# A change to a kernel

A Trainium2 kernel in raw Bass. Each change is traced through the code before it is run; then its result is given, and at the end why.

## The inputs

From the reference program:

~~~python
D_MODEL = 1024
BATCH = 1
SEQ = 256
DEPTH = 1
D_POOL = D_MODEL // 2
POOL_WINDOWS = (2, 4, 8, 16)
N_POOL_GROUPS = len(POOL_WINDOWS)
POOL_GROUP_DIM = D_POOL // N_POOL_GROUPS
V_HEAD_DIM = 64
N_HEADS = (D_MODEL // 2) // V_HEAD_DIM
D_ATTN = N_HEADS * V_HEAD_DIM
D_MIX = D_POOL + D_ATTN
QK_NOPE_DIM = 64
QK_ROPE_DIM = 32
QK_DIM = QK_NOPE_DIM + QK_ROPE_DIM
Q_LORA_RANK = D_MODEL // 4
KV_LORA_RANK = D_MODEL // 8
ROPE_THETA = 10000.0
Q_BLOCK = 128
D_IN_PROJ = D_POOL + Q_LORA_RANK + KV_LORA_RANK + QK_ROPE_DIM
N_EXPERTS = 32
TOP_K = 4
D_EXPERT = D_MODEL
SWIGLU_ALPHA = 1.702
SWIGLU_LIMIT = 7.0
MOE_BLOCK = 128
RMS_EPS = 1e-6
HEAD_DIM = 64
N_HEADS_2 = D_MODEL // HEAD_DIM
ML_HEADS = N_HEADS_2 // 4
FOX_HEADS = (N_HEADS_2 - ML_HEADS) // 2
MOBA_HEADS = N_HEADS_2 - ML_HEADS - FOX_HEADS
FOX_W = FOX_HEADS * HEAD_DIM
ML_W = ML_HEADS * HEAD_DIM
MOBA_W = MOBA_HEADS * HEAD_DIM
ML_CHUNK = 64
ML_CONV = 4
MOBA_BLOCK = 256
MOBA_TOPK = 3
ALIBI_MAX = 8.0
def setup_inputs(seed=0):
    out = dict(first_inputs(seed))
    for name, value in second_inputs(seed + 1).items():
        if name != "x":
            out[name + "_2"] = value
    return out
def setup_inputs(seed=0):
    import zlib
    import numpy as np
    out = dict(_drawn_inputs(seed))
    spreads = {}
    factors = {'b_gate_up': 8.0,
     'b_down': 8.0,
     'b_ada_2': 5.238,
     'norm1_g_2': 8.0,
     'norm2_g_2': 8.0,
     'fox_f_bias_2': 8.0,
     'fox_q_g_2': 8.0,
     'fox_k_g_2': 8.0,
     'ml_conv_b_2': 64.0,
     'ml_i_bias_2': 64.0,
     'ml_f_bias_2': 8.0,
     'ml_h_g_2': 53.041,
     'moba_q_g_2': 8.0,
     'moba_k_g_2': 8.0}
    for name, (base, spread) in spreads.items():
        noise = np.random.default_rng([zlib.crc32(name.encode()), seed]).standard_normal(out[name].shape)
        drawn = base * np.exp(spread * noise) if base else spread * noise
        out[name] = __import__('jax').numpy.asarray(drawn.astype(out[name].dtype))
    for name, factor in factors.items():
        out[name] = (out[name] * factor).astype(out[name].dtype)
    return out
~~~

## The kernel

This version passes the check below. Parts that the changes do not touch are left out, as marked.

~~~python
from contextlib import ExitStack
import concourse.bass as bass
from concourse import mybir
F32 = mybir.dt.float32
BF16 = mybir.dt.bfloat16
I32 = mybir.dt.int32
ALU = mybir.AluOpType
ACT = mybir.ActivationFunctionType
AX = mybir.AxisListType
P = 128
D = 1024
T = 256
NT = T // P
KD = D // P
# ... lines 15 to 28 left out
EXPERTS, TOPK, FE = 32, 4, 1024
# ... lines 30 to 33 left out
HD = 64
FOX, ML, MOBA = 6, 4, 6
# ... lines 36 to 42 left out
SLOTS, SLOT = 12, 2048
CW = SLOT // KD
# ... lines 45 to 51 left out
                               + spans(C_MQ, C_MV) + list(range(-(-IN2 // IN2_W)))))
IN2_CHUNKS = [split(IN2, IN2_W)[i] for i in IN2_ORDER]
def in2_ready(lo, hi):
    return max(IN2_ORDER.index(i) for i in spans(lo, hi)) + 1
R_FOX, R_MOBA, R_CONV = in2_ready(C_FQ, C_FV), in2_ready(C_BQ, C_BV), in2_ready(C_MQ, C_MV)
R_GATES = max(in2_ready(C_FF, C_MQ), in2_ready(C_MI, C_MO))
# ... lines 58 to 71 stand in the diff
def ada_at(i):
    if i < ADA_FIRST:
# ... lines 74 to 80 stand in the diff
for _name, _n in (("c_2", 8), ("g_attn_norm", 8), ("g_q_a", 2), ("g_kv_a", 1), ("pool_scale", 4), ("b_pool", 4),
                  ("g_out_pool", 4), ("norm1_g_2", 8), ("norm2_g_2", 8), ("g_ffn_norm", 8), ("g_out_attn", 4), ("ml_conv_w_2", 16), ("ml_conv_b_2", 4), ("ml_h_g_2", 2),
                  ("fox_q_g_2", 1), ("fox_k_g_2", 1), ("moba_q_g_2", 1), ("moba_k_g_2", 1)):
    VEC_ROWS[_name] = (_at, _n)
    _at += _n
NVEC = _at
# ... lines 87 to 91 left out
for _name, _n in (("ident", P), ("ones", P), ("tri_inc", P), ("tri_exc", P), ("mask", P), ("iota", PASSES * P),
                  ("slope", NT * MOBA), ("bias_row", 16), ("inv", HALF), ("pass_expert", 96), ("pass_block", 96), ("pass_floor", 96),
                  ("pass_rank", 16), ("pick", EXPERTS + 1)):
# ... lines 95 to 101 left out
S_ATTN, S_LAT, S_MIX, S_FFN, S_FINAL, S_NORM1, S_HEADS, S_ML, S_NORM2 = range(9)
# ... lines 103 to 105 left out
diff_done diff_kept mixed_done pooled_kept pool_sq pool_sum pool_cols ada_kept mod_turned mod_cols
# ... lines 107 to 113 left out
moe_done x_summed x_squared z_ready r_ready x_scaled ff_ready ff_ln decay_ready cum_done cum_kept cumt_turned bias_rows conv_in conv_turned
# ... lines 115 to 127 left out
def two_blocks(nc, ins, consts, band, out):
    with ExitStack() as ctx:
# ... lines 130 to 133 left out
        ring = sb("ring", [P, SLOTS, SLOT])
        x_sb = sb("x_sb", [P, NT, D])
        rows = sb("rows", [P, NT, D])
        cols = sb("cols", [P, KD, T])
# ... lines 138 to 151 left out
        c_rep = sb("c_rep", [P, KD, 32])
        wide = sb("wide", [P, 1036])
        router = sb("router", [P, KD, EXPERTS])
# ... lines 155 to 164 left out
        rank = sb("rank", [P, NT, EXPERTS + 1])
        gates = sb("gates", [P, NT, EXPERTS + 1])
# ... lines 167 to 169 left out
        brouter = sb("brouter", [P, EXPERTS])
# ... lines 171 to 173 left out
        sig = {name: sem(name) for name in SIGNALS}
        landed = [sem(f"slot{i}_landed") for i in range(SLOTS)]
        chunk_used = sem("chunk_used")
# ... lines 177 to 205 left out
        xg = work[:, 640:1152].rearrange("p (k s) -> p k s", k=KD)
# ... lines 207 to 238 left out
        def slot(n):
            return ring[:, n % SLOTS, :]
# ... lines 241 to 244 left out
        def chunk_source(n):
# ... lines 246 to 249 left out
            if n < N_QB:
                a, w = IN1_CHUNKS[n - N_IN1]
                return ins["w_in"][0][:, a:a + w].rearrange("(k p) n -> p k n", p=P), KD, w
            if n == N_QB:
                return ins["w_q_b"][0].rearrange("(k p) n -> p k n", p=P), 2, HEADS * QK
            if n == N_KVB:
                return ins["w_kv_b"][0].rearrange("(k p) n -> p k n", p=P), 1, 1024
            if n < N_MOE:
                return by_rows(ins["w_out"][0], (n - N_OUT1) * 2 * P, D, 2), 2, D
            n_ = n
            if n_ < N_OUT2:
                a, w = IN2_CHUNKS[n_ - N_IN2]
                return ins["w_in_2"][0][:, a:a + w].rearrange("(k p) n -> p k n", p=P), KD, w
            if n_ < N_GU2:
                return by_rows(ins["w_out_2"][0], (n_ - N_OUT2) * 2 * P, D, 2), 2, D
            if n_ < N_DN2:
                j, up = divmod(n_ - N_GU2, 2)
                a = up * D_FF + j * CW
                return ins["w_gate_up_2"][0][:, a:a + CW].rearrange("(k p) n -> p k n", p=P), KD, CW
# ... lines 269 to 274 left out
        heads2 = [(h // 2, 3 + h // 2, HD * (h % 2), C_FV + HD * h, h) for h in range(FOX)]
        heads2 += [(12 + h // 2, 14 + h // 2, HD * (h % 2), C_MV + HD * h, SOFT + h) for h in range(ML)]
        heads2 += [(6 + h // 2, 9 + h // 2, HD * (h % 2), C_BV + HD * h, FOX + h) for h in range(MOBA)]
        ML_LO, ML_HI = FOX, FOX + ML
        GROUPS_OF = {1: [(0, HEADS)], 2: [(0, FOX), (ML_LO, ML_HI), (ML_HI, ML_HI + MOBA)]}
        OUT_AT = {0: 0, ML_LO: 384, ML_HI: 640}
        def attention_heads(block_no):
# ... lines 282 to 285 left out
            else:
                for i, (qt, kt_, base, v, row) in enumerate(heads2):
                    first = max(lo for lo, _ in GROUPS_OF[2] if lo <= i)
                    yield (HEADS + i, qk[base:base + HD, qt, :], qk[base:base + HD, kt_, :],
                           lambda kt, v=v: proj[:, kt, v:v + HD], row, ML_LO <= i < ML_HI, (i - first) * HD)
        def is_ml(g):
            return HEADS + ML_LO <= g < HEADS + ML_HI
# ... lines 293 to 299 left out
        ATT_SCALE = {1: float(QK) ** -0.5, 2: float(HD) ** -0.5}
        block = ctx.enter_context(nc.Block())
        @block.sync
        def _(sp):
            def load(n):
                src, k, w = chunk_source(n)
                if n >= SLOTS:
                    sp.wait_ge(chunk_used, n - SLOTS + 1)
                dst = slot(n)[:, 0:k * w].rearrange("p (k n) -> p k n", k=k)
                sp.dma_start(dst, src).then_inc(landed[n % SLOTS], 16)
            def load_small(dst, src, name, **kw):
                sp.dma_start(dst, src, **kw).then_inc(sig[name], 16)
# ... lines 312 to 320 left out
            for n in range(SLOTS):
# ... lines 322 to 338 left out
            for name, (at, n) in VEC_ROWS.items():
# ... lines 340 to 342 left out
                if name in ("fox_q_g_2", "fox_k_g_2", "moba_q_g_2", "moba_k_g_2"):
                    load_small(vec[at:at + 1, 0:HD], src, "vec2_in")
                    load_small(vec[at:at + 1, HD:P], src, "vec2_in")
# ... lines 346 to 348 left out
                    load_small(vec[at:at + n, :], src.rearrange("o (k p) -> (o k) p", p=P), "vec2_in")
            for n in range(SLOTS, N_MOE):
                load(n)
                if n == SLOTS:
                    for i in range(3):
                        load_small(bdown_f[32 * i:32 * i + 32, :], ins["b_down"][0], "bdown_in")
# ... lines 355 to 361 stand in the diff
                    load_small(bias14[:, 10:14], ins["ml_i_bias_2"][0].partition_broadcast(P), "bias14_in")
            with sp.Fori(0, EXPERTS) as e:
                for c in range(SLOTS):
                    s = (N_MOE + c) % SLOTS
                    sp.wait_ge(chunk_used, e * SLOTS + (N_MOE + c - SLOTS + 1))
                    if c < KD:
                        sp.dma_start(ring[:, s, :], gu_dram[bass.ds(e * KD + c, 1), :, :]
                                     .rearrange("o p n -> (o p) n")).then_inc(landed[s], 16)
                    else:
                        sp.dma_start(ring[:, s, :].rearrange("p (o k n) -> p o k n", o=1, k=2),
                                     dn_dram[bass.ds(e * 4 + (c - KD), 1), :, :, :]
                                     .rearrange("o p k n -> p o k n")).then_inc(landed[s], 16)
# ... lines 374 to 380 stand in the diff
                        for c in range(SLOTS):
                            if c < KD:
                                sp.dma_start(ring[:, c, :], gu_dram[bass.ds(e * KD + c, 1), :, :]
                                             .rearrange("o p n -> (o p) n")).then_inc(sig["o_loaded"], 16)
                            else:
                                sp.dma_start(ring[:, c, :].rearrange("p (o k n) -> p o k n", o=1, k=2),
                                             dn_dram[bass.ds(e * 4 + (c - KD), 1), :, :, :]
# ... lines 388 to 394 stand in the diff
        def _(pe):
            def need(n):
                pe.wait_ge(landed[n % SLOTS], 16 * (n // SLOTS + 1))
            turned = [0]
            def turn_rows(wait_rows, by_tile=True):
                for t in range(NT):
                    pe.wait_ge(sig["rows_ready"], wait_rows - (NT - 1 - t if by_tile else 0))
                    for k in range(KD):
# ... lines 403 to 415 left out
            def ada(i):
                g, k = ADA_CHUNKS[i]
                if i == 0:
                    pe.wait_ge(sig["c_ready"], 1)
                elif k == 0:
                    pe.wait_ge(sig["ada_kept"], g)
                n = ada_at(i)
                need(n)
                for j in range(4):
                    mm = pe.matmul(bank(7)[32 * j:32 * j + 32, :], c_rep[:, k, :], slot(n)[:, j * 512:(j + 1) * 512],
                                   start=(k == 0), stop=(k == KD - 1))
                mm.then_inc(chunk_used, 1)
            for i in range(ADA_FIRST):
                ada(i)
            def project(chunks, base_n, banks, first, between=None):
                for c, (a, w) in enumerate(chunks):
# ... lines 432 to 436 left out
                    for t in range(NT):
                        for k in range(KD):
                            mm = pe.matmul(bank(b)[:, t * w:(t + 1) * w], cols[:, k, t * P:(t + 1) * P],
                                           chunk(n)[:, k, :], start=(k == 0), stop=(k == KD - 1))
                    mm.then_inc(chunk_used, 1)
                    for other in (between or {}).get(c + 1, ()):
# ... lines 443 to 452 left out
            for i in range(ADA_FIRST, ADA_NEXT):
                ada(i)
# ... lines 455 to 461 left out
            mm.then_inc(chunk_used, 1)
            need(N_KVB)
            for t in range(NT):
                if t:
                    pe.wait_ge(sig["qkv_kept"], 2)
                for a in (0, 512):
                    mm = pe.matmul(bank(4 * t + a // 512), lat[:, 2, t * P:(t + 1) * P],
                                   chunk(N_KVB)[:, 0, a:a + 512], start=True, stop=True)
            mm.then_inc(chunk_used, 1)
# ... lines 471 to 490 left out
                mm = pe.matmul(bank(2 + g // 2)[:, (g % 2) * T:(g % 2 + 1) * T], wpool[:, g, :],
                               diff[:, g, :], start=True, stop=True)
            mm.then_inc(sig["mixed_done"], 1)
            pe.wait_ge(sig["k_roped"], 1)
            for b in range(4):
                pe.wait_ge(sig["q_cols"], b + 1)
# ... lines 497 to 504 stand in the diff
                for t in range(NT):
                    for g in range(GROUPS):
                        mm = pe.matmul(bank(6)[:, t:t + 1], pool_sq[:, g, t * P:(t + 1) * P], ones[:, 0:1],
                                       start=(g == 0), stop=(g == GROUPS - 1))
                mm.then_inc(sig["pool_sum"], 1)
            def scores(head):
# ... lines 511 to 527 left out
            def attention(block_no, extra=None, started=0):
                heads = list(attention_heads(block_no))
                n_heads = len(heads)
                for i in range(n_heads + 2):
                    if started <= i < n_heads:
                        scores(heads[i])
                        for other in (extra or {}).get(i, ()):
                            other()
                    if 0 < i <= n_heads:
                        g = heads[i - 1][0]
                        scores_used(pe, g)
                        if g >= 2:
                            pe.wait_ge(sig["pt_kept"], g - 1)
                        elif g == 0:
                            pe.wait_ge(sig["pooled_kept"], 1)
                        for b in range(3):
                            mm = pe.transpose(bank(2 + g % 2)[:, b * P:(b + 1) * P],
                                              probs[:, g % 2, b * P:(b + 1) * P], ident)
                        mm.then_inc(sig["probs_turned"], 1)
                    if i >= 2:
                        g, _, _, v, _, _, oc = heads[i - 2]
                        pe.wait_ge(sig["pt_kept"], g + 1)
                        if g and oc == 0:
                            pe.wait_ge(sig["o_free"], 1 + [lo for lo, _ in GROUPS_OF[2]].index(i - 2))
                        pe.matmul(bank(4)[:, oc:oc + HD], pt[:, g % 2, 0:P], v(0), start=True, stop=True)
                        pe.matmul(bank(5)[:, oc:oc + HD], pt[:, g % 2, P:2 * P], v(0), start=True, stop=False)
                        mm = pe.matmul(bank(5)[:, oc:oc + HD], pt[:, g % 2, 2 * P:3 * P], v(1),
                                       start=False, stop=True)
                        mm.then_inc(sig["pv_done"], 1)
# ... lines 557 to 564 stand in the diff
                                   chunk(base_n + c)[:, k % 2, h * 512:(h + 1) * 512],
                                   start=(k == 0), stop=(k == KD - 1))
                return mm
            def project_out_start(base_n, chunks=(0, 1)):
                for c in chunks:
                    need(base_n + c)
# ... lines 571 to 573 left out
                    mm.then_inc(chunk_used, 1)
            def project_out_end(base_n):
                need(base_n + 2)
                need(base_n + 3)
                for t, halves in PARTS:
                    for k in range(4, KD):
                        mm = out_columns(base_n, k // 2, k, t, halves)
                        if (t, halves) == PARTS[-1] and k % 2:
                            mm.then_inc(chunk_used, 1)
                        elif k == KD - 1:
                            mm.then_inc(sig["out_half"], 1)
            pe.wait_ge(sig["pool_cols"], 4)
            project_out_start(N_OUT1, (0,))
# ... lines 587 to 591 left out
            mm.then_inc(sig["att_turned"], 1)
            project_out_start(N_OUT1, (1,))
            pe.wait_ge(sig["att_cols"], 4)
            project_out_end(N_OUT1)
            def turn_mod(g, b):
                pe.wait_ge(sig["ada_kept"], g + 1)
# ... lines 598 to 611 stand in the diff
                for j in range(4):
# ... lines 613 to 621 stand in the diff
            mm.then_inc(sig["logits_done"], 1)
            pe.wait_ge(sig["routed"], 1)
            pe.matmul(bank(5)[:, 0:32], const("tri_exc"), chosen[:, 0, :], start=True, stop=True)
            pe.matmul(bank(5)[:, 32:64], ones, chosen[:, 0, :], start=True, stop=False)
            pe.matmul(bank(5)[:, 32:64], const("tri_exc"), chosen[:, 1, :], start=False, stop=True)
            pe.matmul(bank(5)[:, 64:96], ones, chosen[:, 0, :], start=True, stop=False)
# ... lines 628 to 634 left out
            def moe_gather(done):
                for k in range(KD):
# ... lines 637 to 640 left out
            def moe_gate_up(weights, used):
# ... lines 642 to 645 left out
                for k in range(KD):
                    w = weights(k)
                    for b in range(2):
                        for h in range(2):
                            mm = pe.matmul(bank(b)[CAP * h:CAP * (h + 1), :], xg[:, k, :],
                                           w[:, b * FE + h * 512:b * FE + (h + 1) * 512],
                                           start=False, stop=(k == KD - 1))
# ... lines 653 to 671 left out
                                           w[:, (f % 2) * D + h * 512:(f % 2) * D + (h + 1) * 512],
                                           start=False, stop=(f == 7))
                    used(mm, s)
            def moe_scatter(done, tiles=range(NT)):
                for t in tiles:
                    for h in range(2):
# ... lines 678 to 684 stand in the diff
            add_zero(5, start=True, stop=False)
            pe.wait_ge(sig["bias_split"], 2)
            with pe.Fori(0, EXPERTS) as e:
                def ring_w(first):
                    def get(i):
                        s = (N_MOE + first + i) % SLOTS
                        pe.wait_ge(landed[s], e * 16 + 16 * ((N_MOE + first + i) // SLOTS + 1))
# ... lines 692 to 695 left out
                moe_gate_up(ring_w(0), lambda mm, k: mm.then_inc(chunk_used, 1))
# ... lines 697 to 707 left out
                moe_down(ring_w(KD), lambda mm, s: mm.then_inc(chunk_used, 1))
            pe.wait_ge(sig["yb_ready"], EXPERTS + 1)
# ... lines 710 to 712 left out
            with pe.If(n_over > 0):
                with pe.Fori(0, OVER) as j:
                    with pe.If(j < n_over):
# ... lines 716 to 719 left out
                        pe.wait_ge(sig["o_loaded"], j * (16 * SLOTS) + 16 * SLOTS)
                        moe_gate_up(lambda k: ring[:, k, :],
                                    lambda mm, k: mm.then_inc(sig["o_gu"], 1) if k == KD - 1 else None)
                        pe.wait_ge(sig["o_act"], j + 1)
                        moe_turn_act(sig["o_act_turned"])
                        pe.wait_ge(sig["o_actt"], j + 1)
                        pe.wait_ge(sig["o_selt"], j + 1)
                        moe_down(lambda s: ring[:, KD + s, :],
                                 lambda mm, s: mm.then_inc(sig["o_down"], 1) if s == 3 else None)
                        pe.wait_ge(sig["o_yb"], j + 1)
# ... lines 730 to 735 stand in the diff
                pe.wait_ge(sig["heads_ready"], 2 if i < 3 else 4)
                if i >= 2:
                    pe.wait_ge(sig["heads_cols"], i - 1)
                for f in (2 * i, 2 * i + 1):
                    c = (C_FQ + f * P) if f < 6 else (C_BQ + (f - 6) * P)
                    for t in range(NT):
# ... lines 742 to 752 left out
                    mm = pe.transpose(bank(7)[0:48, t * P:(t + 1) * P], bias_p[:, t, :], ident)
                mm.then_inc(sig["cumt_turned"], 1)
            def turn_conv():
                pe.wait_ge(sig["proj_kept"], len(IN1_CHUNKS) + R_CONV)
                for f in range(4):
                    for t in range(NT):
# ... lines 759 to 765 stand in the diff
            between.setdefault(R_GATES + 1, []).append(sum_decay)
            between.setdefault(R_GATES + 2, []).append(turn_bias)
            between.setdefault(R_CONV + 1, []).append(turn_conv)
            def first_scores():
                pe.wait_ge(sig["heads_cols"], 6)
                for head in list(attention_heads(2))[:2]:
                    scores(head)
# ... lines 773 to 779 stand in the diff
                for i in halves:
                    j = j0 + i
                    mm = pe.matmul(bank(6 + i), ident[:, 32 * j:32 * j + 1].to_broadcast([P, P]), mod[:, g, :],
                                   start=True, stop=True)
                if halves[-1] == 1:
                    mm.then_inc(sig["bcast_done"], 1)
            spread(1, 0, 0, (0,))
            pe.wait_ge(sig["o_free"], 4)
            turn_rows(7, by_tile=False)
# ... lines 789 to 794 stand in the diff
            turn_rows(9)
            need_cols()
            for j in range(PAIRS + 1):
                if j < PAIRS:
                    if j >= 2:
                        pe.wait_ge(sig["h_ready"], j - 1)
                    if j == 1:
                        pe.wait_ge(sig["bcast_kept"], 2)
                    for up in range(2):
                        n = N_GU2 + 2 * j + up
                        need(n)
                        for t in range(NT):
                            for k in range(KD):
                                mm = pe.matmul(bank(4 + 2 * (j % 2) + up)[:, t * CW:(t + 1) * CW],
                                               cols[:, k, t * P:(t + 1) * P], chunk(n)[:, k, :],
                                               start=(k == 0), stop=(k == KD - 1))
                        mm.then_inc(chunk_used, 1)
# ... lines 812 to 828 left out
            for c in range(FT // 2 - 2):
# ... lines 830 to 833 left out
                mm.then_inc(chunk_used, 1)
            need(N_END - 2)
            need(N_END - 1)
            for t, halves in PARTS:
                for f in range(FT - 4, FT):
                    mm = down_columns(f, t, halves)
                    if (t, halves) == PARTS[-1] and f % 2:
                        mm.then_inc(chunk_used, 1)
# ... lines 842 to 844 left out
        def _(act):
# ... lines 846 to 851 left out
            def keep_cols(scale, shift=None):
                turned[0] += 1
                for k in range(4, KD):
# ... lines 855 to 861 left out
            do.tell(nc.scalar.activation(c_rep[:, :, :], vcol[:, a:a + KD].unsqueeze(2).to_broadcast([P, KD, 32]),
                                         ACT.Silu), "c_ready")
            keep_cols(lambda k: col("g_attn_norm", k))
            def keep_proj(dst, chunks, banks, base_n, between=None):
                for c, (a, w) in enumerate(chunks):
                    act.wait_ge(chunk_used, base_n + c + 1)
# ... lines 868 to 870 left out
                    for other in (between or {}).get(c + 1, ()):
# ... lines 872 to 877 left out
            act.wait_ge(chunk_used, N_QB + 1)
# ... lines 879 to 881 left out
            act.wait_ge(chunk_used, N_KVB + 1)
# ... lines 883 to 916 left out
            def attention(block_no, extra=None, started=0):
                heads = list(attention_heads(block_no))
                n_heads = len(heads)
                for i in range(n_heads + 1):
                    if started <= i < n_heads:
                        exps(i, heads[i])
                    if i:
                        g = heads[i - 1][0]
                        act.wait_ge(sig["probs_turned"], g + 1)
                        if g >= 2:
                            act.wait_ge(sig["pv_done"], g - 1)
                        do.tell(nc.scalar.copy(pt[:, g % 2, :], bank(2 + g % 2)[:, 0:384]), "pt_kept")
                    for other in (extra or {}).get(i, ()):
                        other()
            attention(1)
# ... lines 932 to 937 left out
            for t in range(NT):
                do.step(nc.scalar.activation(gexp[:, t, :], lg[:, t, 0:EXPERTS], ACT.Exp, bias=small[:, t:t + 1]))
# ... lines 940 to 953 left out
            with act.Fori(0, EXPERTS) as e:
# ... lines 955 to 961 left out
                act.wait_ge(chunk_used, e * SLOTS + (N_MOE + SLOTS))
# ... lines 963 to 977 left out
            for i in range(2 * NT):
                t = i % NT
                act.wait_ge(sig["x_summed" if i < NT else "z_ready"], t + 1)
# ... lines 981 to 1014 left out
            between = {R_FOX: [lambda: squares(0)], R_MOBA: [lambda: squares(1)]}
            for i in range(3):
                between.setdefault(R_FOX + 2 + i, []).append(lambda i=i: keep_soft(i))
                between.setdefault(R_MOBA + 2 + i, []).append(lambda i=i: keep_soft(3 + i))
            between.setdefault(R_GATES, []).append(log_sigmoid)
            between.setdefault(R_CONV + 1, []).append(keep_conv)
            for i, head in enumerate(list(attention_heads(2))[:2]):
                between[R_CONV + 1].append(lambda i=i, head=head: exps(i, head))
            keep_proj(proj, IN2_CHUNKS, (4, 5), N_IN2, between)
# ... lines 1024 to 1033 left out
            attention(2, {2: [lambda: conv_tanhs(0, 1)], 3: [lambda: conv_tanhs(2, 3)], ML_HI + 1: [ml_finish]}, started=2)
# ... lines 1035 to 1043 left out
            for j in range(PAIRS + 1):
                if j < PAIRS:
                    act.wait_ge(chunk_used, N_GU2 + 2 * j + 1)
# ... lines 1047 to 1061 left out
        def _(dve):
# ... lines 1063 to 1071 left out
            def rstd(request, n, first=0, width=None):
                at = slice(first, first + (width or STAT_W[request]))
                src, dst = stat(ms, request)[:, at], stat(rs, request)[:, at]
                do.step(v.tensor_scalar(src, src, 1.0 / n, EPS, ALU.mult, ALU.add))
                rsqrt(dst, src, rsqrt_tmp[:, 0:at.stop - at.start])
                return dst
            def norm_rows(request, t):
# ... lines 1079 to 1081 left out
                r_ = rstd(request, D, t, 1)
# ... lines 1083 to 1127 left out
            r_ = rstd(S_LAT, 1)
# ... lines 1129 to 1172 left out
            def square_pooled():
                do.tell(v.tensor_tensor(pool_sq, pooled, pooled, ALU.mult), "pool_sq")
            def keep_pooled():
# ... lines 1176 to 1178 left out
            def keep_pool_sums():
                dve.wait_ge(sig["pool_sum"], 1)
                do.step(v.tensor_copy(stat(ms, S_MIX)[:, 0:NT], bank(6)[:, 0:NT]))
            def keep_ada(g):
                dve.wait_ge(sig["bada_in"], 64)
                dve.wait_ge(chunk_used, ada_at(KD * g + KD - 1) + 1)
                do.tell(v.tensor_tensor(mod[:, g, :], bank(7), mod[:, g, :], ALU.add), "ada_kept")
            def row_max(i, head):
# ... lines 1187 to 1198 left out
                for t in range(NT):
                    a, w = (0, P) if t == 0 else (P, T)
                    ins_ = v.tensor_tensor_reduce(
                        out=probs[:, g % 2, a:a + w], in0=bank(g % 2)[:, a:a + w], in1=ml_e[:, a:a + w],
                        scale=0.25 * float(HD) ** -0.5, scalar=0.0, op0=ALU.mult, op1=ALU.add,
# ... lines 1204 to 1208 left out
            def group_end(lo, hi, last):
# ... lines 1210 to 1225 left out
                for t in range(NT):
                    ins_ = v.tensor_tensor(rows[:, t, at:at + n * HD].rearrange("p (h d) -> p h d", h=n),
                                           bank(4 + t)[:, 0:n * HD].rearrange("p (h d) -> p h d", h=n),
                                           den_all[:, lo:hi, t:t + 1].to_broadcast([P, n, HD]), ALU.mult)
# ... lines 1230 to 1233 left out
            def attention(block_no, extra=None, started=0):
                heads = list(attention_heads(block_no))
                for i, head in enumerate(heads):
                    if i >= started:
                        row_max(i, head)
                    for other in (extra or {}).get(i, ()):
                        other()
                    for lo, hi in GROUPS_OF[block_no]:
                        if i == hi + 1:
# ... lines 1243 to 1250 stand in the diff
                                               scalar=0.0, op0=ALU.mult, op1=ALU.add,
                                               accum_out=st[:, NT + t:NT + t + 1]))
            r_mix = rstd(S_MIX, 512)
            ratio = small[:, 120:120 + NT]
            do.step(v.reciprocal(ratio, r_mix[:, 0:NT]))
            do.step(v.tensor_tensor(ratio, ratio, r_mix[:, NT:2 * NT], ALU.mult))
            for t in range(NT):
                do.tell(v.tensor_scalar(att[:, t, :], att[:, t, :], ratio[:, t:t + 1], None, ALU.mult), "att_rows")
            def part_done(product, t, h, last_chunk):
                if (t, h) == (NT - 1, 1):
                    dve.wait_ge(chunk_used, last_chunk)
                elif (t, h) != (0, 1):
                    dve.wait_ge(sig["out_half"], 2 * product + 1 + t)
            for t in range(NT):
                for h in range(2):
                    part_done(0, t, h, N_OUT1 + 4)
# ... lines 1267 to 1269 left out
                norm_rows(S_FFN, t)
            def keep_mod(g, b):
                dve.wait_ge(sig["mod_turned"], g + 1)
                do.tell(v.tensor_copy(modc[:, 16 * g:16 * g + 16].rearrange("p (j q) -> p j q", j=4),
                                      bank(b).rearrange("p (q j r) -> p j q r", q=4, j=4)[:, :, :, 0]), "mod_cols")
            def norm_gain(i, at, name):
# ... lines 1276 to 1283 stand in the diff
            do.step(v.memset(gates[:, :, :], 0.0))
            dve.wait_ge(sig["parts_done"], 1)
            do.tell(v.tensor_copy(logit_parts, bank(4)[:, 0:T]), "parts_kept")
            dve.wait_ge(sig["logits_done"], 1)
            dve.wait_ge(sig["brouter_in"], 16)
            do.step(v.tensor_tensor(lg[:, :, 0:EXPERTS],
                                    bank(5)[:, 0:NT * EXPERTS].rearrange("p (t e) -> p t e", t=NT),
                                    brouter[:, :].unsqueeze(1).to_broadcast([P, NT, EXPERTS]), ALU.add))
            for t in range(NT):
                do.step(v.max(top[:, t, :], lg[:, t, :]))
                do.step(v.match_replace(out=lr[:, t, :], in_to_replace=top[:, t, :], in_values=lg[:, t, :],
                                        imm_value=-BIG))
# ... lines 1296 to 1302 stand in the diff
                do.step(v.scalar_tensor_tensor(out=gates[:, t, 0:EXPERTS], in0=gexp[:, t, :],
                                               scalar=small[:, 4 + t:5 + t], in1=chosen[:, t, :],
                                               op0=ALU.mult, op1=ALU.mult))
            dve.wait_ge(sig["ranks_done"], 1)
            counts = bank(5)[0:1, 64:96].unsqueeze(1).to_broadcast([1, 3, EXPERTS])
            flag, upto = small[0:1, 16:112], lr_row
# ... lines 1309 to 1312 left out
            do.step(v.tensor_scalar(rank[:, :, 0:EXPERTS], gexp, 1.0, None, ALU.subtract))
# ... lines 1314 to 1328 left out
            def keep_x(done):
                a = VEC_ROWS["g_ffn_norm"][0]
                v.tensor_tensor(xg, bank(2).rearrange("p (k s) -> p k s", k=KD),
                                vcol[:, a:a + KD].unsqueeze(2).to_broadcast([P, KD, CAP]), ALU.mult).then_inc(done, 1)
            def gate_up(clipped, n, up_done, up_n):
                v.tensor_scalar(g_min, bank(0), LIMIT, None, ALU.min).then_inc(clipped, 1)
                v.tensor_scalar(u_clip, bank(1), -LIMIT, LIMIT, ALU.max, ALU.min).then_inc(up_done, 1)
                dve.wait_ge(clipped, n)
                dve.wait_ge(up_done, up_n)
                v.scalar_tensor_tensor(out=u_clip, in0=u_clip, scalar=1.0, in1=g_min, op0=ALU.add,
                                       op1=ALU.mult).then_inc(up_done, 1)
            pick_gather(0, slice(0, CAP), sig["picked"])
# ... lines 1341 to 1349 stand in the diff
                                    const("pass_rank", 1).unsqueeze(2).to_broadcast([1, 16, 96]), ALU.is_equal))
            do.step(v.tensor_tensor(list_eq, list_eq, flag.unsqueeze(1).to_broadcast([1, 16, 96]), ALU.mult))
            for i, name in enumerate(("pass_expert", "pass_block")):
                do.step(v.tensor_tensor(list_w, list_eq, const(name, 1).unsqueeze(1).to_broadcast([1, 16, 96]),
                                        ALU.mult))
                do.step(v.tensor_reduce(list_f[:, 16 * i:16 * i + 16], list_w, AX.X, ALU.add))
            do.step(v.tensor_copy(list_f[:, 32:33], upto[:, 95:96]))
            do.tell(v.tensor_copy(lists[:, 0:33], list_f[:, 0:33]), "lists_ready")
            with dve.Fori(0, EXPERTS) as e:
                pick_scatter(e, slice(0, P), sig["sel_ready"])
                pick_gather(e + 1, slice(0, CAP), sig["picked"])
                dve.wait_ge(chunk_used, e * SLOTS + (N_MOE + KD))
# ... lines 1362 to 1371 left out
            with dve.If(n_over > 0):
                with dve.Fori(0, OVER) as j:
                    with dve.If(j < n_over):
                        e = dve.value_load(lists[0:1, bass.ds(j, 1)], min_val=0, max_val=EXPERTS - 1)
# ... lines 1376 to 1388 left out
            for t in range(NT):
                dve.wait_ge(sig["moe_done"], t + 1)
                for h in range(2):
                    xs = x_sb[:, t, h * 512:(h + 1) * 512]
                    ins_ = v.tensor_tensor(xs, bank(4 + 2 * t + h), xs, ALU.add)
                    if h:
                        do.tell(ins_, "x_summed")
# ... lines 1396 to 1401 left out
            r_ = rstd(S_FINAL, D)
            dve.wait_ge(sig["x_squared"], 4)
            st = stat(ms, S_NORM1)
            do.tell(v.tensor_tensor(st, st, r_, ALU.mult), "r_ready")
            do.step(v.tensor_tensor(st, st, r_, ALU.mult))
            r2 = rstd(S_NORM1, D)
            do.step(v.tensor_tensor(r2, r2, r_, ALU.mult))
            for t in range(NT):
                do.tell(v.tensor_scalar(rows[:, t, :], z_rows[t], r2[:, t:t + 1], None, ALU.mult), "rows_ready")
# ... lines 1411 to 1416 stand in the diff
                    n = NT * i + t
                    dve.wait_ge(sig["qk_sq"], n + 1)
                    do.tell(v.tensor_reduce(st[:, 12 * n:12 * n + 12],
                                            sq_buf[n % 2].rearrange("p (h d) -> p h d", h=12), AX.X, ALU.add), "sq_used")
                r_ = rstd(S_HEADS, HD, 24 * i, 24)
                for t in range(NT):
                    view = proj[:, t, c:c + 768].rearrange("p (h d) -> p h d", h=12)
                    do.tell(v.tensor_tensor(view, view, r_[:, 12 * t:12 * t + 12].unsqueeze(2).to_broadcast([P, 12, HD]),
# ... lines 1425 to 1439 left out
            do.step(v.tensor_scalar(bias_c[:, :, 0:FOX], cum[:, :, 0:FOX], -float(HD) ** 0.5, None, ALU.mult))
# ... lines 1441 to 1471 left out
            ml_st, ml_r = (stat(x_, S_ML).rearrange("p (t h) -> p t h", t=NT) for x_ in (ms, rs))
            def conv_silus(*channels):
                for c in channels:
                    dve.wait_ge(sig["conv_tanh"], c + 1)
                    y_ = qk[:, 12 + c, :]
                    do.tell(v.scalar_tensor_tensor(out=y_, in0=conv_x[:, c, 0:T], scalar=1.0, in1=y_, op0=ALU.add,
                                                   op1=ALU.mult), "conv_silu")
            def ml_squares():
                for t in range(NT):
                    do.step(v.tensor_tensor(ml_sq, y_ml[:, t], y_ml[:, t], ALU.mult))
                    do.step(v.tensor_reduce(ml_st[:, t, :], ml_sq, AX.X, ALU.add))
            def ml_gate():
                dve.wait_ge(sig["ml_tanh"], 1)
                do.step(v.tensor_scalar(ml_r, ml_r, 0.5, None, ALU.mult))
                for t in range(NT):
                    do.step(v.tensor_tensor(y_ml[:, t], y_ml[:, t],
# ... lines 1488 to 1496 stand in the diff
                    g_, xs = gate_b[:, h * 512:(h + 1) * 512], x_sb[:, t, h * 512:(h + 1) * 512]
                    tmp = rows[:, t, h * 512:(h + 1) * 512]
                    do.step(v.tensor_tensor(tmp, bank(base + 2 * t + h), g_, ALU.mult))
                    do.tell(v.tensor_tensor(xs, xs, tmp, ALU.add), tell)
            dve.wait_ge(sig["bcast_kept"], 1)
            for t in range(NT):
                add_gated(0, t, "gate_used", 1, N_OUT2 + 4)
# ... lines 1504 to 1506 left out
            for j in range(PAIRS):
                dve.wait_ge(sig["silu_ready"], j + 1)
                dve.wait_ge(chunk_used, N_GU2 + 2 * j + 2)
# ... lines 1510 to 1515 left out
            for t in range(NT):
                add_gated(4, t, "out_ready", 2, N_END)
# ... lines 1518 to 1532 left out
_INS = ["x", "positions", "g_attn_norm", "w_in", "w_pool", "b_pool", "pool_scale", "g_q_a", "w_q_b", "g_kv_a", "w_kv_b",
        "g_out_pool", "g_out_attn", "w_out", "g_ffn_norm", "w_router", "b_router", "w_gate_up", "b_gate_up", "w_down",
        "b_down", "g_final", "c_2", "w_ada_2", "b_ada_2", "norm1_g_2", "norm2_g_2", "w_in_2", "fox_f_bias_2",
        "fox_q_g_2", "fox_k_g_2", "ml_conv_w_2", "ml_conv_b_2", "ml_i_bias_2", "ml_f_bias_2", "ml_h_g_2",
        "moba_q_g_2", "moba_k_g_2", "w_out_2", "w_gate_up_2", "w_down_2"]
def shape_constants():
# ... lines 1539 to 1553 left out
    put("slope", (tok * slopes[None, None, :] * np.float32(HD ** 0.5)).reshape(P, -1))
    put("inv", np.tile((np.float32(10000.0) ** (-np.arange(HALF, dtype=np.float32) / np.float32(HALF)))[None], (P, 1)))
    j = np.arange(96)
    put("pass_expert", (j % EXPERTS)[None])
    put("pass_block", (j // EXPERTS + 1)[None])
    put("pass_floor", ((j // EXPERTS + 1) * CAP)[None])
    put("pass_rank", np.arange(1, 17)[None])
    put("pick", (i[:, None] % EXPERTS == np.arange(EXPERTS + 1)[None, :]) & (np.arange(EXPERTS + 1)[None, :] < EXPERTS))
# ... lines 1562 to 1584 left out
~~~

## The check

Each version is built for the chip and then run in the instruction-level simulator with its race detector on. The run must end, and the outputs must be finite and agree with the reference within bounds. A version can fail by a data race, a semaphore race, a deadlock, NaN or inf, wrong values, a read of memory that it has not written, or a refusal by the build. The simulator fills memory that was never written with NaN and refuses most reads of bytes that still belong to an earlier tile.

## Change 1, to the kernel above

~~~diff
--- before.py
+++ after.py
@@ -58,14 +58,17 @@
 assert R_FOX < R_MOBA < R_GATES < R_CONV < len(IN2_CHUNKS) - 1
 ADA_CHUNKS = [(g, k) for g in range(3) for k in range(KD)]
 PAIRS = D_FF // CW
-ADA_FIRST, ADA_NEXT, ADA_MID = 2, 4, 18
+ADA_FIRST, ADA_NEXT = 2, 4
 N_IN1 = ADA_FIRST
 N_QB = N_IN1 + len(IN1_CHUNKS) + ADA_NEXT - ADA_FIRST
 N_KVB = N_QB + 1
-N_OUT1 = N_KVB + 1 + ADA_MID - ADA_NEXT
-N_MOE = N_OUT1 + 4 + len(ADA_CHUNKS) - ADA_MID
-N_IN2 = N_MOE + EXPERTS * SLOTS
-N_OUT2 = N_IN2 + len(IN2_CHUNKS)
+N_OUT1 = N_KVB + 1
+N_ADA0 = N_OUT1 + 4
+N_MOE = N_ADA0 + KD - ADA_NEXT
+N_ADA1 = N_MOE + EXPERTS * SLOTS
+N_IN2 = N_ADA1 + KD
+N_ADA2 = N_IN2 + len(IN2_CHUNKS)
+N_OUT2 = N_ADA2 + KD
 N_GU2 = N_OUT2 + 4
 N_DN2 = N_GU2 + 2 * PAIRS
 N_END = N_DN2 + FT // 2
@@ -74,7 +77,9 @@
         return i
     if i < ADA_NEXT:
         return N_QB - ADA_NEXT + i
-    return N_KVB + 1 + i - ADA_NEXT if i < ADA_MID else N_OUT1 + 4 + i - ADA_MID
+    if i < KD:
+        return N_ADA0 + i - ADA_NEXT
+    return N_ADA1 + i - KD if i < 2 * KD else N_ADA2 + i - 2 * KD
 ADA_OF = {ada_at(i): gk for i, gk in enumerate(ADA_CHUNKS)}
 VEC_ROWS = {}
 _at = 0
@@ -355,7 +360,7 @@
                 if n == SLOTS + 2:
                     load_small(router[:, :, :], ins["w_router"][0].rearrange("(k p) e -> p k e", p=P), "router_in")
                     load_small(brouter[:, :], ins["b_router"][0].partition_broadcast(P), "brouter_in")
-                if n == N_OUT1:
+                if n == SLOTS + 4:
                     load_small(gfin[:, :], ins["g_final"].partition_broadcast(P), "gfin_in")
                     load_small(bias14[:, 0:6], ins["fox_f_bias_2"][0].partition_broadcast(P), "bias14_in")
                     load_small(bias14[:, 6:10], ins["ml_f_bias_2"][0].partition_broadcast(P), "bias14_in")
@@ -374,7 +379,7 @@
             sp.wait_ge(sig["lists_ready"], 1)
             n_over = sp.value_load(lists[0:1, 32:33], min_val=0, max_val=16)
             with sp.If(n_over > 0):
-                sp.wait_ge(chunk_used, N_IN2)
+                sp.wait_ge(chunk_used, N_ADA1)
                 with sp.Fori(0, OVER) as j:
                     with sp.If(j < n_over):
                         e = sp.value_load(lists[0:1, bass.ds(j, 1)], min_val=0, max_val=EXPERTS - 1)
@@ -388,7 +393,7 @@
                                              .rearrange("o p k n -> p o k n")).then_inc(sig["o_loaded"], 16)
                         sp.wait_ge(sig["o_down"], j + 1)
                         sp.sem_inc(sig["o_ring_back"], 1)
-            for n in range(N_IN2, N_END):
+            for n in range(N_ADA1, N_END):
                 load(n)
             sp.wait_ge(sig["out_stored"], 16 * 4)
         @block.tensor
@@ -497,8 +502,6 @@
                 turn_heads("k", k_rows, b)
             pe.wait_ge(sig["vec2_in"], VEC_DMAS * 16)
             pe.transpose(bank(6)[:, 0:NVEC], vec[:, :], ident[0:NVEC, 0:NVEC]).then_inc(sig["vec2_turned"], 1)
-            ada(ADA_NEXT)
-            ada(ADA_NEXT + 1)
             def pool_sums():
                 pe.wait_ge(sig["pool_sq"], 1)
                 pe.wait_ge(sig["vec2_cols"], 1)
@@ -557,8 +560,7 @@
             pe.wait_ge(sig["k_cols"], 4)
             def adas(lo, hi):
                 return [lambda i=i: ada(i) for i in range(lo, hi)]
-            attention(1, {0: adas(6, 8), 1: adas(8, 9), 2: [pool_sums] + adas(9, 10), 3: adas(10, 12), 4: adas(12, 14),
-                          5: adas(14, 16), 6: adas(16, 17), 7: adas(17, ADA_MID)})
+            attention(1, {2: [pool_sums]})
             def out_columns(base_n, c, k, t, halves=(0, 1)):
                 for h in halves:
                     mm = pe.matmul(bank(2 * t + h), cols[:, k, t * P:(t + 1) * P],
@@ -598,14 +600,11 @@
                 for q in range(4):
                     mm = pe.transpose(bank(b)[:, q * P:(q + 1) * P], mod[:, g, q * P:(q + 1) * P], ident)
                 mm.then_inc(sig["mod_turned"], 1)
-            for i in range(ADA_MID, ADA_MID + 3):
+            for i in (ADA_NEXT, ADA_NEXT + 1):
                 ada(i)
-            turn_mod(0, 6)
-            turn_mod(1, 5)
-            ada(ADA_MID + 3)
             pe.wait_ge(sig["x_added"], 4)
             turn_rows(4)
-            ada(ADA_MID + 4)
+            ada(ADA_NEXT + 2)
             need_cols()
             pe.wait_ge(sig["router_in"], 16)
             for k in (0, 4):
@@ -613,9 +612,8 @@
                     mm = pe.matmul(bank(4)[32 * j:32 * j + 32, 0:T], router[:, k + j, :], cols[:, k + j, :],
                                    start=(k == 0), stop=(k == 4))
             mm.then_inc(sig["parts_done"], 1)
-            ada(ADA_MID + 5)
+            ada(ADA_NEXT + 3)
             pe.wait_ge(sig["parts_kept"], 1)
-            pe.wait_ge(sig["mod_cols"], 2)
             for t in range(NT):
                 mm = pe.matmul(bank(5)[:, t * EXPERTS:(t + 1) * EXPERTS], logit_parts[:, t * P:(t + 1) * P],
                                const("pick")[:, 0:EXPERTS], start=True, stop=True)
@@ -678,7 +676,7 @@
                         mm = pe.matmul(bank(4 + 2 * t + h), sel_t[CAP * h:CAP * (h + 1), t * P:(t + 1) * P],
                                        yb[CAP * h:CAP * (h + 1), :], start=False, stop=False)
                 mm.then_inc(done, 1)
-            turn_mod(2, 3)
+            turn_mod(0, 3)
             add_zero(4, 6, 7, start=True, stop=False)
             pe.wait_ge(sig["picked"], 1)
             moe_gather(sig["gathered"])
@@ -730,6 +728,9 @@
                         moe_scatter(sig["o_scattered"])
             for t in range(NT):
                 add_zero(4 + 2 * t, 5 + 2 * t, start=False, stop=True).then_inc(sig["moe_done"], 1)
+            pe.wait_ge(sig["x_summed"], 2)
+            for i in range(KD, 2 * KD):
+                ada(i)
             turn_rows(6)
             need_cols()
             def turn_soft(i):
@@ -759,7 +760,7 @@
                         mm = pe.transpose(bank(2 + f // 2)[:, (f % 2) * T + t * P:][:, 0:P],
                                           proj[:, t, C_MQ + f * P:C_MQ + (f + 1) * P], ident)
                 mm.then_inc(sig["conv_turned"], 1)
-            between = {}
+            between = {2: [lambda: turn_mod(1, 7)]}
             for i in range(3):
                 between.setdefault(R_FOX + 2 + i, []).append(lambda i=i: turn_soft(i))
                 between.setdefault(R_MOBA + 2 + i, []).append(lambda i=i: turn_soft(3 + i))
@@ -773,7 +774,8 @@
             between[R_CONV + 1].append(first_scores)
             project(IN2_CHUNKS, N_IN2, (4, 5), len(IN1_CHUNKS), between)
             pe.wait_ge(sig["proj_kept"], len(IN1_CHUNKS) + len(IN2_CHUNKS))
-            attention(2, started=2)
+            attention(2, {i: adas(2 * KD + 2 * (i - ML_HI - 1), 2 * KD + 2 * (i - ML_HI)) for i in range(ML_HI + 1, ML_HI + 5)},
+                      started=2)
             def spread(g, j0, first, halves=(0, 1)):
                 if first:
                     pe.wait_ge(sig["bcast_kept"], first)
@@ -789,6 +791,7 @@
             spread(1, 0, 0, (1,))
             need_cols()
             project_out_start(N_OUT2)
+            turn_mod(2, 4)
             project_out_end(N_OUT2)
             spread(2, 2, 1)
             pe.wait_ge(sig["gate_used"], 4)
@@ -1243,8 +1246,7 @@
                             group_end(lo, hi, heads[hi - 1])
                 lo, hi = GROUPS_OF[block_no][-1]
                 group_end(lo, hi, heads[-1])
-            attention(1, {0: [lambda: keep_ada(0), square_pooled], 1: [keep_pooled], 3: [keep_pool_sums],
-                          5: [lambda: keep_ada(1)]})
+            attention(1, {0: [square_pooled], 1: [keep_pooled], 3: [keep_pool_sums]})
             st = stat(ms, S_MIX)
             for t in range(NT):
                 do.step(v.tensor_tensor_reduce(out=rows[:, t, 512:1024], in0=att[:, t, :], in1=att[:, t, :], scale=1.0,
@@ -1276,8 +1278,6 @@
                 a = VEC_ROWS[name][0]
                 do.step(v.scalar_tensor_tensor(out=modg[:, 8 * i:8 * i + 8], in0=modc[:, at:at + 8], scalar=1.0,
                                                in1=vcol[:, a:a + 8], op0=ALU.add, op1=ALU.mult))
-            keep_mod(0, 6)
-            keep_mod(1, 5)
             keep_cols(lambda k: col("g_ffn_norm", k))
             do.step(v.memset(lg[:, :, EXPERTS:EXPERTS + 4], BIG))
             do.step(v.memset(rank[:, :, :], -1.0))
@@ -1296,7 +1296,7 @@
             do.step(v.tensor_scalar(small[:, 0:NT], top[:, :, 4], -1.0, None, ALU.mult))
             do.tell(v.tensor_tensor(chosen, lr[:, :, 0:EXPERTS], lg[:, :, 0:EXPERTS], ALU.not_equal), "routed")
             do.tell(v.tensor_copy(small[:, 4:6], small[:, 0:2]), "shifted")
-            keep_ada(2)
+            keep_ada(0)
             dve.wait_ge(sig["exp_ready"], 2)
             do.step(v.reciprocal(small[:, 4:6], small[:, 2:4]))
             for t in range(NT):
@@ -1341,9 +1341,8 @@
             pick_bias(sel_b, 0, sig["selb_ready"])
             dve.wait_ge(sig["gathered"], 1)
             keep_x(sig["xg_ready"])
-            keep_mod(2, 3)
+            keep_mod(0, 3)
             norm_gain(0, 8, "norm1_g_2")
-            norm_gain(1, 32, "norm2_g_2")
             do.step(v.tensor_tensor_scan(out=upto, data0=ones[0:1, 0:96], data1=flag, initial=0.0,
                                          op0=ALU.mult, op1=ALU.add))
             do.step(v.tensor_tensor(list_eq, upto.unsqueeze(1).to_broadcast([1, 16, 96]),
@@ -1411,6 +1410,8 @@
             dve.wait_ge(sig["x_scaled"], 2)
             keep_cols(lambda k: modg[:, k:k + 1], lambda k: modc[:, k:k + 1])
             do.step(v.memset(conv_x[:, :, 0:3], 0.0))
+            keep_ada(1)
+            keep_mod(1, 7)
             st = stat(ms, S_HEADS)
             for i, c in enumerate((C_FQ, C_BQ)):
                 for t in range(NT):
@@ -1488,9 +1489,12 @@
                                             ml_r[:, t, :].unsqueeze(2).to_broadcast([P, ML, HD]), ALU.mult))
                 do.tell(v.scalar_tensor_tensor(out=rows[:, :, 384:640], in0=proj[:, :, C_MO:C_MO + 256], scalar=1.0,
                                                in1=rows[:, :, 384:640], op0=ALU.add, op1=ALU.mult), "rows_ready")
-            attention(2, {3: [lambda: conv_silus(0, 1)], 4: [lambda: conv_silus(2, 3)], ML_HI + 2: [ml_squares], ML_HI + 3: [lambda: rstd(S_ML, HD)], ML_HI + 4: [ml_gate]},
+            attention(2, {3: [lambda: conv_silus(0, 1)], 4: [lambda: conv_silus(2, 3)], ML_HI + 2: [ml_squares], ML_HI + 3: [lambda: rstd(S_ML, HD)], ML_HI + 4: [ml_gate],
+                          ML_HI + 5: [lambda: keep_ada(2)]},
                       started=2)
             keep_cols(lambda k: col("ml_h_g_2", 0) if k == 3 else 1.0)
+            keep_mod(2, 4)
+            norm_gain(1, 32, "norm2_g_2")
             def add_gated(base, t, tell, product, last_chunk):
                 for h in range(2):
                     part_done(product, t, h, last_chunk)
~~~

### Trace

1. The hunks in order.
   - Constants: `ADA_MID` goes. Group 0's tail sits at `N_ADA0`, group 1 at `N_ADA1` after the MoE chunks, group 2 at `N_ADA2` after the w_in_2 chunks.
   - `ada_at`: follows the new layout.
   - SP: the `gfin`/`bias14` loads move to `n == SLOTS + 4`. The overflow wait and the final load loop start at `N_ADA1`.
   - PE: ada calls leave the head phase and attention(1) (bank 7). Four calls sit around `turn_rows(4)`, eight follow `x_summed`, eight run inside attention(2).
   - PE: `turn_mod(0,3)`, `turn_mod(1,7)` and `turn_mod(2,4)` replace banks 6, 5, 3. The wait on `mod_cols` goes.
   - DVE: `keep_ada`, `keep_mod` and `norm_gain` move to match.

2. Chunk numbers. D_IN_PROJ is 928, and two tiles of width w share a 512-column bank, so w is at most 256 and IN1 has at least 4 chunks. With 4: N_IN1=2, N_QB=8, N_KVB=9, N_OUT1=10, N_ADA0=14, N_MOE=18, N_ADA1=402, N_IN2=410. `ada_at(4)`=14, `ada_at(7)`=17, `ada_at(8)`=402, `ada_at(15)`=409, `ada_at(16)`=N_ADA2, `ada_at(23)`=N_OUT2-1. No gap and no overlap.

3. Does PE consume in that order, given that `chunk_used` is one counter? PE takes w_out 10..13, then ada 4, 5, 6, 7 as 14..17, then MoE 18..401, ada 8..15, w_in_2, ada 16..23, and w_out_2. In attention(2), ML_HI=10: i=11 gives `adas(16,18)`, i=12 (18,20), i=14 (22,24). All i lie in `started <= i < 16`, so every call runs. The order matches.

4. Do the chunk sources resolve? `chunk_source`'s opening lines are left out. Ada chunks already sat below N_QB and N_MOE in the old numbering, so the printed range tests cannot be what catches them; `ADA_OF` is rebuilt from `ada_at`.

5. Ring in MoE. N_MOE+0=18 uses slot 6, loaded once before by n=6. The wait is 16*(18//12+1)=32, the second load. For c=11, 29 uses slot 5, loaded by 5 and 17, and the wait is 48. Each expert adds 16 to each slot. N_ADA1=402 uses slot 6 again, and its load waits `chunk_used >= 391`. The formulas are free of the base's residue.

6. Is `n == SLOTS + 4` reached? `range(12, 18)` includes 16, whereas `n == N_OUT1` would be 10 and never met. The load after chunk 16 is behind `chunk_used >= 5`, which early projections satisfy. Does the earlier DMA overwrite bytes still in use? The allocation of `gfin` and `bias14` is left out; no printed line shows them shared.

7. Bank 7 for group 0. k=0..3 now wait through the whole of attention(1) and project_out before k=4..7. The old program kept group 2's k=0,1 partial sums in bank 7 across project_out, and earlier groups across heads, so those phases do not write it. The printed attention matmuls write banks 2..5 and pool_sums bank 6. By the Trainium skill's PSUM page, a `first_mm` clears bits only in its own bank and quadrants, so other banks leave this accumulation alone.

8. `keep_ada(0)` waits `chunk_used >= 18`, which ada(7) gives before the logits matmuls. There is no cycle: ada(7) needs no DVE result beyond those already waited for. `turn_mod(0,3)` waits `ada_kept >= 1`, so `add_zero(4, 6, 7, ...)` after it cannot overtake the read of bank 7.

9. The removed `mod_cols` wait guarded bank 5 against `turn_mod(1,5)`, which has also gone. The earlier readers of bank 5 are group_end in DVE, which precedes the DVE rows that feed project_out and `x_added`, and ACT's copies into `cols`, for which PE waits at `att_cols` 4. Bank 6's turn is gone likewise.

10. Group 1. PE waits `x_summed >= 2`; DVE's tile 1, h=1 add reads bank 4+2+1=7, and its increment is that second one. Then ada(8) waits `ada_kept >= 1` and starts bank 7 afresh. `turn_rows(6)` follows before `keep_ada(1)`. Could it write bank 7? Its bank lines are left out, yet `turn_rows(4)` ran with ada's partial sums in bank 7, so the printed pattern points to other banks.

11. `keep_ada(1)` waits `chunk_used >= 410`, already given. `turn_mod(1,7)` runs after w_in_2 chunk 1, waits `ada_kept >= 2`, and reuses bank 7 only after the read. DVE sits in `keep_mod(1,7)` until `mod_turned` is 2. Can PE be held there by DVE? Chunks 0 and 1 use banks 4 and 5, evacuated by ACT, and the DVE head work that ACT's later steps need comes afterwards. No circle forms.

12. The next user of bank 7 is turn_bias, which comes at R_GATES+2, after the turn_soft call at R_FOX+2; turn_soft waits `heads_ready >= 2`, and DVE produces that after `keep_mod(1,7)` in its FIFO. Whichever bank turn_soft takes, the read is ordered.

13. Group 2 in attention(2). ML heads are 6..9 and may use further banks in the left-out scores lines. At i=10 PE runs `scores_used(pe, g)` for head 9; the first ada comes at i=11, behind that wait. ada(16) needs `ada_kept >= 2`, met in step 11.

14. `keep_ada(2)` runs at DVE i=15 after `row_max(15)`. PE issues ada(23) at i=14 and scores(15) after it, so DVE reaches a satisfied wait. Spread's first half writes bank 6. The second half writes bank 7 only after `pe.wait_ge(sig["o_free"], 4)`, whose last increment belongs to the final group_end, behind `keep_ada(2)` on DVE.

15. `turn_mod(2,4)`: bank 4's attention output is read before `o_free` 4. Between it and the FFN's first write of bank 4 stands `turn_rows(9)`, whose rows DVE makes after `keep_mod(2,4)`. project_out uses banks 0..3. DVE waits for `mod_turned` 3, and PE issues that without DVE help beyond need_cols, which DVE's `keep_cols` precedes.

16. Column values: group 0 fills modc 0..15, so `norm_gain(0, 8)` has its scale. Group 1 fills 16..31, and group 2 fills 32..47, so `norm_gain(1, 32)` follows `keep_mod(2,4)`. ACT's second-block column scaling depends on rows made after those DVE writes. `spread(1,...)` reads `mod` group 1 after `ada_kept` 2, `spread(2,...)` group 2 after 3.

17. `c_rep` is now read until late attention(2). Its own `sb` line is printed; a later alias would be in left-out lines, and none is shown. No allocation grows.

18. Forecast: no fault found. The riskiest new access is ada group 2 in bank 7 during attention(2), closed by `scores_used` before i=11 and by the `o_free` wait of 4 before spread. What remains open is hidden buffer sharing of `gfin`, `bias14` or `c_rep`.

Verdict before the run: it passes the check (chance of passing: 77 in 100).

### Result

The version passed the check. It also gave the right result on a Trainium2 chip.

## Why change 1 passed

A near version deadlocked:

~~~text
DeadlockException: Deadlock detected!
simulate(): machine quiescent with 41 timeline(s) still parked — deadlock:
  core 0 I-1241: parked on SemWait { wait: SyncWait { sync_type: semaphore, id: 122, ant_name: Some("rows_ready"), wait_mode: sem_ge_imm, wait_value: Some(5), wait_reg: None }, receive_overhead_ns: 29 }
  core 0 I-2749: parked on Devic
~~~

From that version to this one:

~~~diff
--- before.py
+++ after.py
@@ -361,5 +361,5 @@
                     load_small(router[:, :, :], ins["w_router"][0].rearrange("(k p) e -> p k e", p=P), "router_in")
                     load_small(brouter[:, :], ins["b_router"][0].partition_broadcast(P), "brouter_in")
-                if n == N_OUT1:
+                if n == SLOTS + 4:
                     load_small(gfin[:, :], ins["g_final"].partition_broadcast(P), "gfin_in")
                     load_small(bias14[:, 0:6], ins["fox_f_bias_2"][0].partition_broadcast(P), "bias14_in")
~~~

The easiest place to break was the loads of `gfin` and `bias14`. They sit inside `for n in range(SLOTS, N_MOE):`, so their condition must name a chunk from 12 to `N_MOE - 1`. This change takes the 14 middle ada chunks out of `N_OUT1`. With four w_in chunks it drops from 24 to 10, and `N_MOE` becomes 18. The condition `if n == SLOTS + 4:` means 16, which the loop reaches, so the loads are issued.

The near version kept `if n == N_OUT1:`, which at 10 is never true, so `gfin_in` and `bias14_in` get no increment. Its message shows a wait for `rows_ready` at 5. That is the first-tile wait of `turn_rows(6)`, since 6 - (2 - 1 - 0) = 5, so PE had passed the eight ada calls before it. DVE makes those rows after the final normalisation, so it is likely that a left-out wait on `gfin_in` held that chain. The message does not print that wait, and its second entry is cut off. The rule comes from the code: a load under an equality test is issued only if the loop takes that value.

The moved ada groups held too: each `keep_ada` waits for its last chunk, and each next group waits for `ada_kept`.

The trace in hindsight. The forecast was right. Step 6 decided it: it computed 16 inside `range(12, 18)` and 10 outside, which is the near version's fault, though step 18 ranked bank 7 as the riskier place.

Step 15 is false in "PE issues that without DVE help beyond need_cols": `turn_mod(2, 4)` also waits for `ada_kept` at 3, which DVE's `keep_ada(2)` gives. That call stands before `keep_mod(2, 4)` on DVE, so no cycle follows.

Steps 4, 10, 12, 13 and 14 rest partly on left-out lines: the ada chunk source, `turn_rows` banks, `turn_soft` banks, score banks and the `o_free` increment. The pass settles for this run the open doubt over shared bytes of `gfin`, `bias14` and `c_rep`.

To carry over. When a change renumbers a chunk schedule, recompute every equality test inside the load loops against the loop's new range, because a small load tied to a moved constant can silently never be issued.
